# A change to a kernel

A Trainium2 kernel in Tile for eight cores. Each change is traced through the code before it is run; then its result is given, and at the end why.

## The inputs

From the reference program:

~~~python
D_MODEL = 1024
BATCH = 1
SEQ = 1024
DEPTH = 2
GRID_W = 64
CTX_LEN = 256
D_MIX = D_MODEL
D_RET = D_MIX // 2
D_RWKV = D_MIX - D_RET
HEAD_DIM = 64
N_RET_HEADS = D_RET // HEAD_DIM
N_RWKV_HEADS = D_RWKV // HEAD_DIM
RET_CHUNK = 128
LORA_W = 64
LORA_A = 64
SHIFT_K = 3
D_SHIFT = 3 * D_RWKV + LORA_W + LORA_A
D_IN = 4 * D_RET + D_SHIFT + D_RWKV
ROPE_BASE = 10000.0
NORM_EPS = 1e-6
RWKV_GN_EPS = 64e-5
IN_SPLITS = [D_RET, 2 * D_RET, 3 * D_RET, 4 * D_RET, 4 * D_RET + D_SHIFT]
RWKV_SPLITS = [D_RWKV, 2 * D_RWKV, 3 * D_RWKV, 3 * D_RWKV + LORA_W]
kernel_name = 'hymba_retention_rwkv7_prefix_dit'
~~~

The reference program's inputs, by name, type and shape, before any split over the cores:

~~~text
x: bfloat16 [1, 1024, 1024]
c: bfloat16 [1, 1024]
ctx: bfloat16 [1, 256, 1024]
c_ctx: bfloat16 [1024]
norm_w: bfloat16 [2, 1024]
w_mod: bfloat16 [2, 1024, 3072]
b_mod: bfloat16 [2, 3072]
w_in: bfloat16 [2, 1024, 4224]
ret_log_gamma: bfloat16 [2, 2, 8]
ret_norm_w: bfloat16 [2, 512]
rwkv_shift_w: bfloat16 [2, 3, 1664]
rwkv_w0: bfloat16 [2, 2, 512]
rwkv_w2: bfloat16 [2, 2, 64, 512]
rwkv_a0: bfloat16 [2, 2, 512]
rwkv_a2: bfloat16 [2, 2, 64, 512]
rwkv_k_k: bfloat16 [2, 512]
rwkv_k_a: bfloat16 [2, 512]
rwkv_r_k: bfloat16 [2, 8, 64]
rwkv_ln_w: bfloat16 [2, 512]
rwkv_ln_b: bfloat16 [2, 512]
w_out: bfloat16 [2, 1024, 1024]
final_norm_w: bfloat16 [1024]
~~~

## The kernel

This version passes the check below. Parts that the changes do not touch are left out, as marked.

~~~python
import math
import ml_dtypes
import numpy as np
import concourse.bass as bass
from concourse import mybir
from concourse.kernels.custom_comms.mesh import (
    tile_mesh_allgather_device,
    tile_mesh_alltoall_device,
)
BF = mybir.dt.bfloat16
F32 = mybir.dt.float32
ACT = mybir.ActivationFunctionType
OP = mybir.AluOpType
ALL = ("core_a", "core_b", "hbm")
GROUPS = [list(range(8))]
L = 2
NCH = 20
DECAY = -0.5 * math.exp(-0.5)
def input_shard_spec():
    return {
        "x": (None, ALL, None),
        "ctx": (None, ALL, None),
# ... lines 23 to 46 left out
    rot = np.zeros((128, 128))
# ... lines 48 to 57 left out
    def two(f, b=None):
        return np.concatenate([f, f if b is None else b], 0).astype(np.float64)
# ... lines 60 to 100 left out
    rope = np.stack([np.cos(ang), np.sin(ang)], 1).astype(ml_dtypes.bfloat16)
    return cst, off, fc, foff, rope
def kernel(tc, ins, outs):
# ... lines 104 to 113 left out
    ) as pa, tc.psum_pool(name="pb", bufs=2) as pb, tc.psum_pool(name="pz", bufs=2) as pz:
        def A(dt=F32):
            return pa.tile([128, 512 if dt == F32 else 1024], dt, name="A", tag="A")
        def B(dt=F32):
            return pb.tile([128, 512 if dt == F32 else 1024], dt, name="B", tag="B")
        def Zt():
            return pz.tile([128, 512], F32, name="Z", tag="Z")
        mm = nc.tensor.matmul
        V, S, G = nc.vector, nc.scalar, nc.gpsimd
        load = {"a": 0.0, "v": 0.0}
        box = {}
        def cost(e, n):
            load[e] += 60 + 1.04 * n if e == "v" else 80 + 0.83 * n
        def evac(o, i, n=512, e=None):
            if e is None:
                e = "a" if load["a"] <= load["v"] else "v"
            cost(e, n)
            if e == "a":
                return S.copy(o, i)
            return V.tensor_copy(o, i)
        def sync_after(a, b):
            tc.add_manual_dep(a.ins, b.ins.name, mybir.DependencyInfo(mybir.DependencyClass.Sync, mybir.DependencyReason.DATA), reason="order")
        def after(a, b):
            tc.add_manual_dep(a.ins, b.ins.name, mybir.DependencyInfo(mybir.DependencyClass.NoSync, mybir.DependencyReason.DATA), reason="order")
        cst = cp.tile([128, cst_np.shape[1]], BF, name="cst")
        r0t = cp.tile([30, 128], BF, name="r0t")
        rows = cp.tile([36, 128], BF, name="rows")
        crow = cp.tile([16, 128], BF, name="crow")
        wm = cp.tile([128, L, 8, 384], BF, name="wm", tag="wo")
        xs = cp.tile([128, 1024], BF, name="xs", tag="xs")
        cs_ = cp.tile([32, 1024], BF, name="cs_", tag="cs_")
        SD, GD, AD = nc.sync.dma_start, nc.gpsimd.dma_start, nc.scalar.dma_start
# ... lines 146 to 155 left out
        wi, wo = [None] * L, [None] * L
        blocks = {3: None, 2: (2048, 2560), 1: (1536, 3712), 4: (1024, 3072), 0: (0, 512)}
        def load_wi(l, js, dep=None):
            if wi[l] is None:
                wi[l] = cp.tile([128, 8, 640], BF, name=f"wi{l}", tag="wi")
            src = ins["w_in"][l, :, :].rearrange("(k p) n -> p k n", p=128)
            for j in js:
                if j == 3:
                    SD(out=wi[l][:, :, 384:512], in_=src[:, :, 3584:3712])
                    continue
                for h, base in enumerate(blocks[j]):
                    b = 128 * j + 64 * h
                    x = SD(out=wi[l][:, :, b : b + 64], in_=src[:, :, bass.ds(pid * 64 + base, 64)])
                    if dep is not None:
                        sync_after(x, dep)
        def load_wo(l, dep=None):
            wo[l] = cp.tile([128, 8, 1024], BF, name=f"wo{l}", tag="wo")
            for h in range(2):
                x = SD(out=wo[l][64 * h : 64 * h + 64],
                   in_=ins["w_out"][l, 512 * h : 512 * h + 512, :].rearrange("(r p) n -> p r n", p=64))
                if dep is not None:
                    sync_after(x, dep)
        V.memset(rows[:], 0.0)
        sw = ins["rwkv_shift_w"]
        def both(v, src):
            GD(out=rows[2 * v : 2 * v + 2, :].rearrange("p (d f) -> p d f", d=2),
               in_=src.unsqueeze(1).to_broadcast([2, 2, 64]))
        w2 = cp.tile([65, L, 128], BF, name="w2")
        xb = cp.tile([128, L, 128], BF, name="xb")
        lgb = cp.tile([128, 4], BF, name="lgb")
# ... lines 186 to 204 left out
        def C(k, p0=0, p1=128):
            return cst[p0:p1, CO[k][0] : CO[k][1]]
        ident = C("id")
        def const(v, name):
            t = cp.tile([128, 1], F32, name=name)
            V.memset(t[:], v)
            return t
# ... lines 212 to 215 left out
        one1 = cp.tile([128, 128], BF, name="one1")
        V.memset(one1[:], 1.0 / 1024)
        cth = cp.tile([16, 128], F32, name="cth")
        csl = cp.tile([16, 128], BF, name="csl")
        S.activation(cth[:], crow[:], ACT.Tanh, scale=0.5)
        ch_ = cp.tile([16, 128], F32, name="ch_")
# ... lines 222 to 225 left out
        cT = cp.tile([128, 16], BF, name="cT")
# ... lines 227 to 229 left out
        vec0 = cp.tile([128, 30], F32, name="vec0")
        V.tensor_copy(vec0[:], pst2[:, 0:30])
        md, scl, shb = [None] * L, [None] * L, [None] * L
        def adaln(l):
            mds = cp.tile([128, 3, 2], F32, name=f"mds{l}")
# ... lines 235 to 241 left out
            m = cp.tile([128, 8, 6], F32, name=f"md{l}")
# ... lines 243 to 246 left out
            scl[l] = cp.tile([128, 8, 2], F32, name=f"scl{l}")
# ... lines 248 to 250 left out
            shb[l] = cp.tile([128, 8, 2], BF, name=f"shb{l}")
            V.tensor_copy(shb[l][:], md[l][:, 0:8, :])
        adaln(0)
        xT = cp.tile([128, 8, 160], F32, name="xT")
        hsC = cp.tile([128, 8, 32], BF, name="hsC")
        hsA = cp.tile([128, 8, 64], BF, name="hsA")
        hsB = cp.tile([128, 8, 64], BF, name="hsB")
        hC = cp.tile([128, 8, 8, 32], BF, name="hC")
        hA = cp.tile([128, 8, 8, 64], BF, name="hA")
        hB = cp.tile([128, 8, 8, 64], BF, name="hB")
        rsx = cp.tile([128, 160], F32, name="rsx")
        b3 = cp.tile([128, 2], F32, name="b3")
        hx = cp.tile([128, 160], BF, name="hx")
        W = 1283
        xP = wp.tile([128, W], BF, name="xP")
        def new_u():
            box["u"] = wp.tile([128, 8, 160], F32, name="u", tag="KR")
            box["sqx"] = wp.tile([128, 8, 160], BF, name="sqx", tag="qk")
# ... lines 269 to 278 left out
        def lnexp():
            return S.preload_act_table_set("natural_log_exp_and_others")
        def warm(n, rhs):
            p = Zt()
            for _ in range(n):
                mm(p[:], lhsT=one1[:], rhs=rhs, start=True, stop=True)
        def norm_x(t0):
            p = B()
            for k in range(8):
                mm(p[:, t0:160], lhsT=one1[:], rhs=box["sqx"][:, k, t0:160], start=(k == 0), stop=(k == 7))
            S.activation(rsx[:, t0:160], p[:, t0:160], ACT.Ln, bias=eps6[:])
            S.activation(rsx[:, t0:160], rsx[:, t0:160], ACT.Exp, scale=-0.5)
        def gathers(*triples):
            with tc.collective(replica_groups=GROUPS, shared_outs=[o for o, _, _ in triples], sems=len(triples)) as cc:
                incs = [cc.remote_dma_broadcast_einops(o, i, remote_sem=sem, repeat=pat)
                        for (o, i, pat), sem in zip(triples, cc.sems)]
                for (o, _, _), inc, sem in zip(triples, incs, cc.sems):
                    cc.wait_inc(sem, inc, acquire=[o])
        def scale_u(l, j):
            S.mul(box["u"][:, j, 32:160], xT[:, j, 32:160], scl[l][:, j, 0:1])
            G.tensor_scalar(box["u"][:, j, 0:32], xT[:, j, 0:32], scl[l][:, j, 1:2], None, OP.mult)
        def norm_h(l):
            norm_x(0)
            if l == 0:
                x = V.tensor_tensor(box["u"][:], xT[:], rsx[:].unsqueeze(1).to_broadcast([128, 8, 160]), OP.mult)
                after(x, box["mds"])
            def mul(dst, a, b):
                if l == 0:
                    d = 1 if a == 0 else 0
                    return V.tensor_tensor(dst[:], box["u"][:, :, a:b], scl[l][:, :, d : d + 1].to_broadcast([128, 8, b - a]), OP.mult)
                return V.tensor_tensor(dst[:], box["u"][:, :, a:b], rsx[:, a:b].unsqueeze(1).to_broadcast([128, 8, b - a]), OP.mult)
# ... lines 310 to 335 left out
        fc = cp.tile([128, fc_np.shape[1]], BF, name="fc")
        late.append(SD(out=fc[:], in_=d_fc[:]))
        rope = cp.tile([128, 2, 1024], BF, name="rope")
        late.append(SD(out=rope[:], in_=d_rope[:]))
        late.append(SD(out=wm[:, 1], in_=ins["w_mod"][1, :, :].rearrange("(k p) n -> p k n", p=128)))
        def FC(k, p0=0, p1=128):
            return fc[p0:p1, FO[k][0] : FO[k][1]]
        dummy = cp.tile([128, 1], BF, name="dummy")
        gate_op = G.tensor_copy(dummy[:], hsB[:, 7, 63:64])
        rkP = wp.tile([128, W], BF, name="rkP")
        vP = wp.tile([128, W], BF, name="vP")
        addT = wp.tile([128, 1280], BF, name="addT")
        gate = wp.tile([128, 1280], BF, name="gate")
        txw = wp.tile([65, 1280], BF, name="txw")
        XTE = wp.tile([128, NCH, 80], BF, name="XTE")
        X2F = wp.tile([128, NCH, 80], BF, name="X2F")
        O1 = wp.tile([128, NCH, 64], BF, name="O1")
        O2 = wp.tile([128, NCH, 64], BF, name="O2")
        Y1 = wp.tile([128, NCH, 64], BF, name="Y1")
        ZN = wp.tile([128, NCH, 64], BF, name="ZN")
        mixT = wp.tile([128, 8, 160], BF, name="mixT")
        got = wp.tile([128, 8, 160], BF, name="got")
# ... lines 358 to 362 left out
        vec = cp.tile([128, 36], F32, name="vec")
        with tc.issue_after(last_h.ins):
            V.tensor_copy(vec[:], pst[:, 0:36])
        lg = cp.tile([128, 4], F32, name="lg")
        lgd = cp.tile([128, 2], F32, name="lgd")
        T = []
        def tables(l):
            t = {}
            def mk(name, shape, dt=BF):
                t[name] = cp.tile(shape, dt, name=f"{name}_{l}")
                return t[name]
            def v(i):
                return vec[:, 2 * i + l : 2 * i + l + 1]
            def vs(b, i):
                return vec[:, b + 3 * l + i : b + 3 * l + i + 1]
            drk, dx, dv = mk("drk", [128, 3, 128]), mk("dx", [128, 3, 128]), mk("dv", [128, 3, 128])
            hv = mk("hv", [128, 4], F32)
            X = V if l == 0 else G
# ... lines 381 to 394 left out
        with tc.issue_after(gate_op.ins), tc.issue_after(last_h.ins):
            G.memset(txw[64:65, :], 1.0)
            tables(0)
            G.tensor_copy(XTE[:, :, 64:80], C("e16").unsqueeze(1).to_broadcast([128, NCH, 16]))
            for t in (O1, O2, Y1):
                G.memset(t[:], 0.0)
            G.memset(addT[0:64, :], 0.0)
# ... lines 402 to 406 left out
        def ret_tables(l):
            t = T[l]
            def mk(name, shape, dt=BF):
                t[name] = cp.tile(shape, dt, name=f"{name}_{l}")
                return t[name]
            lf, lb = lg[:, 2 * l : 2 * l + 1], lg[:, 2 * l + 1 : 2 * l + 2]
            dm, d2 = mk("dm", [128, 128]), cp.tile([128, 2, 128], F32, name="d2", tag="d2")
            r = [S.activation(d2[:, 0], FC("relf"), ACT.Exp, scale=lf), S.activation(d2[:, 1], FC("relb"), ACT.Exp, scale=lb)]
            G.tensor_tensor(d2[:, 0], d2[:, 0], FC("mf"), OP.mult)
            G.tensor_tensor(d2[:, 1], d2[:, 1], FC("mb"), OP.mult)
            G.tensor_tensor(dm[:], d2[:, 0], d2[:, 1], OP.add)
            qd = mk("qd", [64, 2, 128])
            r.append(S.activation(qd[:, 0], FC("qf", 0, 64), ACT.Exp, scale=lf[0:64]))
            r.append(S.activation(qd[:, 1], FC("qb", 0, 64), ACT.Exp, scale=lb[0:64]))
            kd = mk("kd", [128, 2], F32)
            r.append(S.activation(kd[:, 0:1], FC("kf"), ACT.Exp, scale=lf))
            r.append(S.activation(kd[:, 1:2], FC("kb"), ACT.Exp, scale=lb))
            G.tensor_scalar(kd[:], kd[:], 0.125, None, OP.mult)
            cd = mk("cd", [128, 1], F32)
            r.append(S.activation(cd[:], FC("c"), ACT.Exp, scale=lgd[:, l : l + 1]))
            return r
        free = [f"s{i}" for i in range(16)]
        held = {}
        def flat(name):
            tag = free.pop(0)
            o = wp.tile([128, 1280], BF, name=name, tag=tag)
            held[name] = tag
            return o
        def mat(name):
            tag = free.pop(0)
            held[name] = tag
            return wp.tile([128, NCH, 64], BF, name=name, tag=tag)
        def drop(*names):
            for n in names:
                free.append(held.pop(n))
        SEGS = [(0, 256), (256, 512), (768, 512)]
        CG = [(0, 4), (4, 8), (12, 8)]
        def bc(k, n, w=64):
            return C(k).unsqueeze(1).to_broadcast([128, n, w])
        def chv(x):
            return x[:].rearrange("p (c t) -> p c t", t=64)
        def layer(l):
            t = T[l]
            last = l == L - 1
            def vv(i):
                return vec[:, 2 * i + l : 2 * i + l + 1]
            bia = wp.tile([128, 5, 2], F32, name="bia")
            def bias(j):
                p = B()
                for k in range(8):
                    mm(p[:, 0:2], lhsT=wi[l][:, k, j * 128 : j * 128 + 128], rhs=shb[l][:, k, :], start=(k == 0), stop=(k == 7))
                V.tensor_copy(bia[:, j], p[:, 0:2])
            def steps(j, fin, which=(0, 1, 2)):
                for i in which:
                    h, n = ((hC, 256), (hA, 512), (hB, 512))[i]
                    p = B()
                    for k in range(8):
                        mm(p[:, 0:n], lhsT=wi[l][:, k, j * 128 : j * 128 + 128], rhs=h[:, :, k, :],
                           start=(k == 0), stop=(k == 7))
                        if k == 7:
                            fin(i, p[:, 0:n].rearrange("p (r f) -> p r f", r=8), n,
                                bia[:, j, (1 if i == 0 else 0) : (2 if i == 0 else 1)])
                        yield
            def gemm(j, fin, which=(0, 1, 2)):
                for _ in steps(j, fin, which):
                    pass
            queue = []
            def fill(n):
                for _ in range(n):
                    while queue:
                        try:
                            next(queue[0])
                            break
                        except StopIteration:
                            queue.pop(0)
            def view(tile, i, c0, l0):
                if i == 0:
                    return tile[:, c0 : c0 + 256].rearrange("p (r f) -> p r f", r=8)
                return tile[:, l0 : l0 + 1024].rearrange("p (r f) -> p r f", r=8)[:, :, 64 * (i - 1) : 64 * i]
            def to_buf(dst, c0, l0, engs):
                def fin(i, p, n, b):
                    cost(engs[i], n)
                    if engs[i] == "v":
                        box["ev"] = V.tensor_scalar(view(dst, i, c0, l0), p, b, None, OP.add)
                    else:
                        box["ev"] = S.activation(view(dst, i, c0, l0), p, ACT.Identity, bias=b)
                return fin
            def convs(seg, *args):
                tok0, n = seg
                b = tok0 + (1 if tok0 < 256 else 2)
                for tap in range(3):
                    for ps, p0, lhs, c0, src, r0, rev in args:
                        w = src[r0 : r0 + 64, b + tap - 1 : b + tap - 1 + n].rearrange("p (c t) -> p c t", t=64)
                        if rev:
                            w = w[:, :, ::-1]
                        mm(ps[p0 : p0 + 64, 0:n], lhsT=lhs[r0 : r0 + 64, tap, c0 : c0 + 64], rhs=w,
                           start=(tap == 0), stop=(tap == 2))
            def prod(Lf, Rf, fin, n=64, add=None, f=()):
                groups = CG if n <= 64 else [(5 * i, 5) for i in range(4)] if n <= 100 else [(4 * i, 4) for i in range(5)]
                for gi, (c0, per) in enumerate(groups):
                    p = A()
                    if add is not None:
                        mm(p[:, 0 : per * n], lhsT=ident, rhs=add(c0, per), start=True, stop=False)
                    for i in range(per):
                        for d in range(2):
                            q = slice(64 * d, 64 * d + 64)
                            o = p[q, i * n : i * n + n]
                            rr = Rf(c0 + i, d, q)
                            if len(rr.shape) == 3:
                                o = o.rearrange("p (a b) -> p a b", a=rr.shape[1])
                            mm(o, lhsT=Lf(c0 + i, d, q), rhs=rr, start=add is None, stop=add is None or i == per - 1)
                    fin(c0, per, p[:, 0 : per * n].rearrange("p (c t) -> p c t", t=n))
                    fill(f[gi] if gi < len(f) else 0)
            def M(x):
                return lambda c, d, q: x[q, c]
            def into(o, e=None):
                return lambda c0, n, p: evac(o[:, c0 : c0 + n], p, 64 * n, e)
            def P(o, Lm, Rm, e=None):
                prod(M(Lm), M(Rm), into(o, e))
                return o
            def mask(o, k, sl=None):
                def fin(c0, n, p):
                    cost("v", 64 * n)
                    V.tensor_tensor(o[:, c0 : c0 + n], p, bc(k, n), OP.mult)
                return fin
            tanhs = []
            e1x = wp.tile([128, NCH, 65], BF, name="e1x", tag="e1x")
            V.memset(e1x[:, :, 0:1], 1.0)
            tha = flat("tha")
            for sg in SEGS:
                a, n = sg
                p, pa2 = A(), A()
                convs(sg, (p, 0, t["dx"], 0, xP, 0, False), (pa2, 0, t["dx"], 0, xP, 64, False),
                      (pa2, 64, t["dx"], 64, xP, 64, True))
                tanhs.append(S.activation(txw[0:64, a : a + n], p[0:64, 0:n], ACT.Tanh))
                tanhs.append(S.activation(tha[:, a : a + n], pa2[:, 0:n], ACT.Tanh, scale=0.5, bias=t["hv"][:, 2:3]))
            lw = flat("lw")[:].rearrange("p (a b) -> p a b", b=128)
            for a, n in SEGS:
                p = A()
                for i in range(n // 128):
                    mm(p[:, i * 128 : i * 128 + 128], lhsT=txw[:, a + i * 128 : a + i * 128 + 128], rhs=w2[:, l], start=True, stop=True)
                thz = wp.tile([128, 512], F32, name="thz", tag="f", bufs=3)
                tanhs.append(S.activation(thz[:, 0:n], p[:, 0:n], ACT.Tanh, scale=0.5))
                V.tensor_scalar(lw[:, a // 128 : (a + n) // 128].rearrange("p a b -> p (a b)"), thz[:, 0:n], 1.0, None, OP.add)
            bias(2)
            gemm(2, to_buf(rkP, 1, 258, "vvv"), (0,))
            if l == 0:
                load_wi(0, [1, 4, 0], dep=box["ev"])
            gemm(2, to_buf(rkP, 1, 258, "vvv"), (1, 2))
            if l == 0:
                for x in late:
                    sync_after(x, box["ev"])
            else:
                load_wo(l, dep=box["ev"])
            ei = flat("ei")
            pc_ = wp.tile([128, NCH], F32, name="pcd")
            for a, n in SEGS:
                p = A()
                for i in range(n // 128):
                    c = a // 128 + i
                    mm(p[0:64, i * 128 : i * 128 + 128], lhsT=lw[:, c, 0:64], rhs=C("tif"), start=True, stop=True)
                    mm(p[64:128, i * 128 : i * 128 + 128], lhsT=lw[:, c, 64:128], rhs=C("tib"), start=True, stop=True)
                pv = p[:, 0:n].rearrange("p (c t) -> p c t", t=64)
                cs = slice(a // 64, (a + n) // 64)
                tanhs.append(S.activation(e1x[:, cs, 1:65], pv, ACT.Exp, scale=DECAY))
                tanhs.append(S.activation(ei[:, a : a + n], p[:, 0:n], ACT.Exp, scale=-DECAY))
                tanhs.append(S.activation(pc_[:, cs], pv[:, :, 63], ACT.Exp, scale=DECAY))
            drop("lw")
            k2, r2 = flat("k2"), flat("r2")
            sq = flat("sq")
            for sg in SEGS:
                a, n = sg
                pk, pr = A(), A()
                convs(sg, (pk, 0, t["drk"], 0, rkP, 64, False), (pr, 64, t["drk"], 64, rkP, 0, True),
                      (pk, 64, t["drk"], 64, rkP, 64, True), (pr, 0, t["drk"], 0, rkP, 0, False))
                V.tensor_copy(k2[:, a : a + n], pk[:, 0:n])
                S.activation(sq[:, a : a + n], pk[:, 0:n], ACT.Square, scale=vv(1))
                evac(r2[:, a : a + n], pr[:, 0:n], n, "v" if a == 256 else "a")
            pl_ = lnexp()
            for x in tanhs:
                after(pl_, x)
            with tc.issue_after(pl_.ins):
                rn = flat("rn")
                for a, n in SEGS:
                    p = A()
                    mm(p[:, 0:n], lhsT=C("ob"), rhs=sq[:, a : a + n], start=True, stop=True)
                    lnt = wp.tile([128, 512], F32, name="lnt", tag="f", bufs=3)
                    S.activation(lnt[:, 0:n], p[:, 0:n], ACT.Ln, scale=float(2.0**20))
                    S.activation(rn[:, a : a + n], lnt[:, 0:n], ACT.Exp, scale=-0.5, bias=b10[:])
            bias(4)
            gemm(4, to_buf(vP, 1, 258, "aaa"))
            bias(0)
            bias(1)
            qk = wp.tile([128, 1280], BF, name="qk", tag="qk")
            gh = wp.tile([128, 1280], BF, name="gh")
            def fin_gate(i, p, n, b):
                c0, w = (0, 256) if i == 0 else (256 + 512 * (i - 1), 512)
                box["gl"] = S.activation(view(gh, i, 0, 256), p, ACT.Identity, bias=b)
            def silu(lo, hi):
                n = hi - lo
                gm = wp.tile([128, 512], BF, name="gm", tag="gm", bufs=2)
                e = wp.tile([128, 512], F32, name="ge", tag="f", bufs=3)
                G.tensor_scalar(gm[:, 0:n], gh[:, lo:hi], -80.0, None, OP.max)
                S.activation(e[:, 0:n], gm[:, 0:n], ACT.Exp, scale=-1.0)
                S.activation(e[:, 0:n], e[:, 0:n], ACT.Ln, bias=1.0)
                S.activation(gm[:, 0:n], e[:, 0:n], ACT.Exp, scale=-1.0)
                G.tensor_tensor(gate[:, lo:hi], gh[:, lo:hi], gm[:, 0:n], OP.mult)
            gemm(0, to_buf(qk, 0, 256, "aaa"), (0,))
            if not last:
                gemm(1, fin_gate, (0,))
            queue.append(steps(0, to_buf(qk, 0, 256, "aaa"), (1, 2)))
            queue.append(steps(1, fin_gate, (1, 2)))
            fill(4)
            vPr = wp.tile([64, W], BF, name="vPr", tag="vPr")
            G.tensor_copy(vPr[:], vP[64:128, ::-1])
            aa, kap = tha, rn
            V.tensor_scalar(aa[:], tha[:], 0.5, 0.5, OP.mult, OP.add)
            kt = mat("kt")
            km = kt[:].rearrange("p c t -> p (c t)")
            V.tensor_scalar(km, aa[:], vv(2), t["hv"][:, 3:4], OP.mult, OP.add)
            V.tensor_tensor(km, km, k2[:], OP.mult)
            KR = wp.tile([128, NCH, 2, 64], BF, name="KR", tag="KR")
# ... lines 629 to 631 left out
            for (a, n), (c0, nc_) in zip(SEGS, CG):
                s_ = slice(a, a + n)
                c_ = slice(c0, c0 + nc_)
                V.tensor_scalar(rn[:, s_], rn[:, s_], 1e12, vv(1), OP.min, OP.mult)
                V.tensor_tensor(kap[:, s_], rn[:, s_], k2[:, s_], OP.mult)
# ... lines 637 to 642 left out
            G.tensor_tensor(dg[:], bc("i2", NCH), pc_[:].unsqueeze(2).to_broadcast([128, NCH, 64]), OP.mult)
            rk = flat("rk")
            G.tensor_tensor(rk[0:64], r2[0:64], k2[0:64], OP.mult)
            drop("rn", "sq", "tha", "ei", "r2", "k2")
            if l == 0:
                with tc.issue_after(pl_.ins):
                    ret_tables(0)
                    ret_tables(1)
            def kr0(c, d, q):
                return KR[q, c, 0]
            def kr(c, d, q):
                return KR[q, c].rearrange("p a b -> p (a b)")
            load["a"] = load["v"] = 0.0
            XN, Ar = mat("XN"), mat("Ar")
            BT, HT = mat("BT"), mat("HT")
            XT = XTE[:, :, 0:64]
            BG = wp.tile([128, NCH, 2, 64], BF, name="BG")
            BH, GT = BG[:, :, 0, :], BG[:, :, 1, :]
            def fin_two(o1, m1, o2, m2):
                def fin(c0, n, p):
                    cost("v", 64 * n)
                    V.tensor_tensor(o1[:, c0 : c0 + n], p[:, :, 0:64], bc(m1, n), OP.mult)
                    evac(o2[:, c0 : c0 + n], p[:, :, 64:128], 64 * n, "a")
                    G.tensor_tensor(o2[:, c0 : c0 + n], o2[:, c0 : c0 + n], bc(m2, n), OP.mult)
                return fin
            def fin_a(c0, n, p):
                cost("v", 64 * n)
                V.tensor_tensor(XN[:, c0 : c0 + n], p, bc("mxn", n), OP.mult)
                evac(Ar[:, c0 : c0 + n], p, 64 * n, "a")
            def small(o):
                return lambda c0, n, p: evac(o[:, c0 : c0 + n], p, 16 * n)
            prod(kr0, M(bt), fin_a)
            prod(M(bt), kr, fin_two(XT, "mxt", GT, "mi"), n=128)
            S1 = wp.tile([128, NCH, 16], BF, name="S1")
            S2 = wp.tile([128, NCH, 16], BF, name="S2")
            S3 = wp.tile([128, NCH, 16], BF, name="S3")
            X2T, F1 = X2F[:, :, 0:64], X2F[:, :, 64:80]
            def fin_x2(c0, n, p):
                cost("v", 16 * n)
                evac(X2T[:, c0 : c0 + n], p[:, :, 0:64], 64 * n)
                V.tensor_tensor(F1[:, c0 : c0 + n], p[:, :, 64:80], bc("e16", n, 16), OP.add)
            X2N = P(mat("X2N"), XT, XN)
            prod(M(XN), M(XTE), fin_x2, n=80)
            drop("XN")
            G.tensor_tensor(O1[:].rearrange("p c (b w j) -> p c b w j", b=2, w=2)[:, :, :, 0, :],
                            Ar[:].rearrange("p c (b w j) -> p c b w j", b=2, w=2)[:, :, :, 0, :],
                            C("mo1").rearrange("p (b j) -> p b j", b=2).unsqueeze(1).to_broadcast([128, NCH, 2, 16]), OP.mult)
            G.tensor_tensor(O2[:, :, 0:32], Ar[:, :, 0:32], bc("mo2", NCH, 32), OP.mult)
            drop("Ar")
            V2 = mat("V2")
            KB = wp.tile([128, NCH, 128], BF, name="KB")
            def toks(src, dst):
                for c0, n in CG:
                    p = A()
                    for i in range(n):
                        for d in range(2):
                            q = slice(64 * d, 64 * d + 64)
                            mm(p[q, i * 64 : i * 64 + 64], lhsT=src(c0 + i, d, q), rhs=ident[q, q], start=True, stop=True)
                    evac(dst[:, c0 : c0 + n], p[:, 0 : 64 * n].rearrange("p (a b) -> p a b", b=64), 64 * n)
            X4N = P(mat("X4N"), X2T, X2N)
            prod(M(kt), kr, fin_two(BT, "ms", HT, "mi"), n=128)
            prod(M(X2N), M(F1), small(S1), n=16, add=lambda c0, n: F1[:, c0 : c0 + n], f=(1, 1, 1))
            drop("X2N")
            prod(M(X4N), M(S1), small(S2), n=16, add=lambda c0, n: S1[:, c0 : c0 + n], f=(1, 1, 1))
            prod(M(X4N), M(S2), small(S3), n=16, f=(1, 1, 1))
            T16T = mat("T16T")
            def fin_t16(c0, n, p):
                cost("v", 64 * n)
                V.tensor_tensor(T16T[:, c0 : c0 + n].rearrange("p c (b j) -> p c b j", b=4),
                                p.unsqueeze(2).to_broadcast([128, n, 4, 16]),
                                C("m16").rearrange("p (b j) -> p b j", b=4).unsqueeze(1).to_broadcast([128, n, 4, 16]), OP.mult)
            prod(M(X4N), M(S3), fin_t16, n=16, add=lambda c0, n: S2[:, c0 : c0 + n], f=(1, 1, 1))
            drop("X4N")
            T16N = mat("T16N")
            toks(M(T16T), T16N)
            for c0, n in CG:
                p = A()
                for i in range(n):
                    b = (c0 + i) * 64 + (1 if c0 < 4 else 2)
                    for tap in range(3):
                        mm(p[0:64, i * 64 : i * 64 + 64], lhsT=vP[64:128, b + tap - 1 : b + tap + 63],
                           rhs=t["dv"][64:128, tap, 0:64], start=(tap == 0), stop=(tap == 2))
                        s0 = W - 1 - (b + 62 + tap)
                        mm(p[64:128, i * 64 : i * 64 + 64], lhsT=vPr[0:64, s0 : s0 + 64],
                           rhs=t["dv"][0:64, tap, 0:64], start=(tap == 0), stop=(tap == 2))
                evac(V2[:, c0 : c0 + n].rearrange("p a b -> p (a b)"), p[:, 0 : 64 * n], 64 * n)
            toks(kr0, KB[:, :, 0:64])
            def odd(x):
                return lambda c, d, q: x[q, c].rearrange("p (b w j) -> p b w j", b=2, w=2)[:, :, 1, :]
            def odds(o):
                def fin(c0, n, p):
                    evac(o[:, c0 : c0 + n].rearrange("p c (b w j) -> p c b w j", b=2, w=2)[:, :, :, 1, :],
                         p.rearrange("p c (b j) -> p c b j", b=2), 32 * n)
                return fin
            prod(M(O1), odd(T16T), odds(Y1), n=32, f=(0, 1, 1))
            prod(M(BT), M(V2), lambda c0, n, p: evac(KB[:, c0 : c0 + n, 64:128], p, 64 * n))
            prod(M(T16N), odd(Y1), odds(T16T), n=32,
                 add=lambda c0, n: T16T[:, c0 : c0 + n].rearrange("p c (b w j) -> p c b w j", b=2, w=2)[:, :, :, 1, :], f=(0, 1, 1))
            prod(M(Y1), lambda c, d, q: T16N[q, c, 0:16], lambda c0, n, p: evac(T16N[:, c0 : c0 + n, 0:16], p, 16 * n),
                 n=16, add=lambda c0, n: T16N[:, c0 : c0 + n, 0:16], f=(1, 1, 1))
            Y2 = wp.tile([128, NCH, 32], BF, name="Y2")
            prod(M(O2), lambda c, d, q: T16T[q, c, 32:64], lambda c0, n, p: evac(Y2[:, c0 : c0 + n], p, 32 * n), n=32, f=(1, 1, 1))
            prod(M(T16N), M(Y2), lambda c0, n, p: evac(T16T[:, c0 : c0 + n, 32:64], p, 32 * n), n=32,
                 add=lambda c0, n: T16T[:, c0 : c0 + n, 32:64])
            fill(100)
            if l == 0:
                load_wi(1, [3, 2, 1, 4, 0])
            if not last:
                silu(0, 256)
            silu(256, 768)
            silu(768, 1280)
            KH = mat("KH")
            prod(M(bt), M(dg), into(BH))
            prod(M(kt), M(dg), into(KH))
            WU = wp.tile([128, NCH, 128], BF, name="WU")
            flip = [0]
            def fin_wu(c0, n, p):
                flip[0] ^= 1
                cost("v" if flip[0] else "a", 512)
                if flip[0]:
                    V.tensor_scalar(WU[:, c0 : c0 + n], p, -1.0, None, OP.mult)
                else:
                    S.mul(WU[:, c0 : c0 + n], p, -1.0)
            prod(M(T16T), M(KB), fin_wu, n=128)
            def wk(c, d, q):
                return WU[q, c, 0:64]
            t1 = flat("t1")[:, 0:1024]
            t2 = flat("t2")[:, 0:1024]
            G.tensor_tensor(t1, qk[:, 256:1280], rope[:, 0], OP.mult)
            for h in range(2):
                p = A()
                hs = slice(512 * h, 512 * h + 512)
                mm(p[:], lhsT=C("rot"), rhs=qk[:, 256 + 512 * h : 768 + 512 * h], start=True, stop=True)
                V.tensor_tensor(t2[:, hs], p[:], rope[:, 1, hs], OP.mult)
            qr = flat("qr")[0:64]
            kr_ = flat("kr")[0:64]
            G.tensor_copy(qr[:, 0:256], qk[0:64, 0:256])
            G.tensor_copy(kr_[:, 0:256], qk[64:128, 0:256])
            V.tensor_tensor(kr_[:, 256:1280], t1[64:128], t2[64:128], OP.add)
            V.tensor_tensor(qr[:, 256:1280], t1[0:64], t2[0:64], OP.add)
            drop("t1", "t2")
            kdt = flat("kdt")[:].rearrange("p (d a b) -> p d a b", d=2, a=10)
            vt = wp.tile([128, 10, 64], BF, name="vt")
            p = A(BF)
            for c in range(10):
                nc.tensor.transpose(p[:, c * 64 : c * 64 + 64], kr_[:, c * 128 : c * 128 + 128], ident[0:64, 0:64])
            for d in range(2):
                V.tensor_scalar(kdt[:, d].rearrange("p a b -> p (a b)"), p[:, 0:640], t["kd"][:, d : d + 1], None, OP.mult)
            p = A(BF)
            for c in range(10):
                b0 = c * 128 + (1 if c < 2 else 2)
                nc.tensor.transpose(p[:, c * 64 : c * 64 + 64], vP[0:64, b0 : b0 + 128], ident[0:64, 0:64])
            V.tensor_copy(vt[:].rearrange("p a b -> p (a b)"), p[:, 0:640])
            MT, QT = mat("MT"), mat("QT")
            for c0, per in [(4 * i, 4) for i in range(5)]:
                p = A()
                pv = p[:].rearrange("p (c a t) -> p c a t", a=2, t=64)
                cs = slice(c0, c0 + per)
                mm(pv[:, :, 0, :], lhsT=ident, rhs=dg[:, cs], start=True, stop=False)
                mm(pv[:, :, 1, :], lhsT=ident, rhs=KR[:, cs, 1, :], start=False, stop=False)
                for i in range(per):
                    for d in range(2):
                        q = slice(64 * d, 64 * d + 64)
                        mm(p[q, i * 128 : i * 128 + 128], lhsT=wk(c0 + i, d, q),
                           rhs=BG[q, c0 + i].rearrange("p a b -> p (a b)"), start=False, stop=(i == per - 1))
                evac(MT[:, cs], pv[:, :, 0, :], 256, "a")
                evac(QT[:, cs], pv[:, :, 1, :], 256, "v")
            drop("BT", "T16T", "T16N", "kt", "bt", "dg")
            order = [list(range(NCH)), [3, 2, 1, 0] + list(range(19, 3, -1))]
            Zh = wp.tile([128, NCH, 64], BF, name="Zh", tag="vPr")
            V.memset(Zh[:, 0], 0.0)
            for s in range(NCH - 1):
                o = Zt()
                for d in range(2):
                    c = order[d][s]
                    q = slice(64 * d, 64 * d + 64)
                    mm(o[q, 0:64], lhsT=KH[q, c], rhs=V2[q, c], start=True, stop=False)
                for d in range(2):
                    c = order[d][s]
                    q = slice(64 * d, 64 * d + 64)
                    mm(o[q, 0:64], lhsT=BH[q, c], rhs=WU[q, c, 64:128], start=False, stop=False)
                for d in range(2):
                    c = order[d][s]
                    q = slice(64 * d, 64 * d + 64)
                    mm(o[q, 0:64], lhsT=MT[q, c], rhs=Zh[q, s], start=False, stop=True)
                S.copy(Zh[:, s + 1], o[:, 0:64])
                for X, s0, s1 in ((V, 0, 4), (V, 4, 16), (V, 16, 20)):
                    if s + 1 == s1 - 1:
                        c0 = 0 if s0 == 0 else 24 - s1
                        X.tensor_copy(ZN[0:64, s0:s1], Zh[0:64, s0:s1])
                        X.tensor_copy(ZN[64:128, c0 : c0 + s1 - s0], Zh[64:128, s0:s1][:, ::-1])
            drop("MT", "KH")
            if l == 0:
                adaln(1)
                load_wo(0)
            rord = [list(range(10)), [1, 0] + list(range(9, 1, -1))]
            Ss = wp.tile([128, 10, 64], F32, name="Ss", tag="e1x")
            V.memset(Ss[:, 0], 0.0)
            for s0, ns in ((0, 8), (8, 1)):
                pu = A()
                for s in range(ns):
                    for d in range(2):
                        c = rord[d][s0 + s]
                        mm(pu[64 * d : 64 * d + 64, s * 64 : s * 64 + 64], lhsT=kdt[:, d, c], rhs=vt[:, c], start=True, stop=True)
                for s in range(ns):
                    V.scalar_tensor_tensor(Ss[:, s0 + s + 1], Ss[:, s0 + s], t["cd"][:], pu[:, s * 64 : s * 64 + 64], OP.mult, OP.add)
            Sn = wp.tile([128, 10, 64], BF, name="Sn")
            G.tensor_copy(Sn[0:64], Ss[0:64])
            G.tensor_copy(Sn[64:128, 0:2], Ss[64:128, 0:2][:, ::-1])
            G.tensor_copy(Sn[64:128, 2:10], Ss[64:128, 2:10][:, ::-1])
            sc = flat("sc")[:].rearrange("p (a b) -> p a b", b=128)
            for a, n in SEGS:
                p = A()
                cs = slice(a // 128, (a + n) // 128)
                for i in range(n // 128):
                    c = a // 128 + i
                    mm(p[:, i * 128 : i * 128 + 128], lhsT=kr_[:, c * 128 : c * 128 + 128], rhs=qr[:, c * 128 : c * 128 + 128],
                       start=True, stop=True)
                V.tensor_tensor(sc[:, cs], p[:, 0:n].rearrange("p (c t) -> p c t", t=128),
# ... lines 862 to 879 left out
            def groups(x, sl):
                return x[:].rearrange("p (g f) -> p g f", f=256)[:, sl]
            for pc3 in ([0], [2, 3], [1, 4]):
# ... lines 883 to 900 left out
                ysq = wp.tile([128, 512], BF, name="ysq", tag="ysq", bufs=2)
# ... lines 902 to 905 left out
                rs = wp.tile([128, 512], F32, name="rs", tag="f", bufs=3)
                S.activation(rs[:, 0:n], pn[:, 0:n], ACT.Ln, bias=epsm[:])
                S.activation(rs[:, 0:n], rs[:, 0:n], ACT.Exp, scale=-0.5)
                yb = wp.tile([128, 512], BF, name="yb", tag="yb", bufs=2)
# ... lines 910 to 925 left out
            if last:
                fin = cp.tile([128, 8, 128], BF, name="fin", tag="xs")
# ... lines 928 to 948 left out
        rst = cp.tile([128, 1], F32, name="rst")
        S.activation(rst[:], p[:, 0:1], ACT.Ln, bias=eps6[:])
        S.activation(rst[:], rst[:], ACT.Exp, scale=-0.5)
        ot = cp.tile([128, 1024], BF, name="ot", tag="cs_")
        S.mul(ot[:, 0:512], box["pf"][0][:, 0:512], rst[:])
        V.tensor_scalar(ot[:, 512:1024], box["pf"][1][:, 0:512], rst[:], None, OP.mult)
        every = cp.tile([128, 8, 1024], BF, name="every", tag="wo")
# ... lines 956 to 958 left out
~~~

## The check

Each version is built for the chip and then run in the instruction-level simulator with its race detector on. The run must end, and the outputs must be finite and agree with the reference within bounds. A version can fail by a data race, a semaphore race, a deadlock, NaN or inf, wrong values, a read of memory that it has not written, or a refusal by the build. The simulator fills memory that was never written with NaN and refuses most reads of bytes that still belong to an earlier tile. Tile gives a tile its slot at its first write; tiles of one tag take their slots in the order in which the code first writes them, while other ready work may be reordered; a deadlock over slots is found when the kernel is built.

## Change 1, to the kernel above

~~~diff
--- before.py
+++ after.py
@@ -461,8 +461,10 @@
                     h, n = ((hC, 256), (hA, 512), (hB, 512))[i]
                     p = B()
                     for k in range(8):
-                        mm(p[:, 0:n], lhsT=wi[l][:, k, j * 128 : j * 128 + 128], rhs=h[:, :, k, :],
-                           start=(k == 0), stop=(k == 7))
+                        x = mm(p[:, 0:n], lhsT=wi[l][:, k, j * 128 : j * 128 + 128], rhs=h[:, :, k, :],
+                               start=(k == 0), stop=(k == 7))
+                        if box.get("pin") is not None:
+                            after(x, box["pin"])
                         if k == 7:
                             fin(i, p[:, 0:n].rearrange("p (r f) -> p r f", r=8), n,
                                 bia[:, j, (1 if i == 0 else 0) : (2 if i == 0 else 1)])
@@ -471,7 +473,8 @@
                 for _ in steps(j, fin, which):
                     pass
             queue = []
-            def fill(n):
+            def fill(n, pin=None):
+                box["pin"] = pin
                 for _ in range(n):
                     while queue:
                         try:
@@ -479,6 +482,7 @@
                             break
                         except StopIteration:
                             queue.pop(0)
+                box["pin"] = None
             def view(tile, i, c0, l0):
                 if i == 0:
                     return tile[:, c0 : c0 + 256].rearrange("p (r f) -> p r f", r=8)
@@ -514,9 +518,9 @@
                             rr = Rf(c0 + i, d, q)
                             if len(rr.shape) == 3:
                                 o = o.rearrange("p (a b) -> p a b", a=rr.shape[1])
-                            mm(o, lhsT=Lf(c0 + i, d, q), rhs=rr, start=add is None, stop=add is None or i == per - 1)
+                            x = mm(o, lhsT=Lf(c0 + i, d, q), rhs=rr, start=add is None, stop=add is None or i == per - 1)
                     fin(c0, per, p[:, 0 : per * n].rearrange("p (c t) -> p c t", t=n))
-                    fill(f[gi] if gi < len(f) else 0)
+                    fill(f[gi] if gi < len(f) else 0, x)
             def M(x):
                 return lambda c, d, q: x[q, c]
             def into(o, e=None):
@@ -593,8 +597,6 @@
                     lnt = wp.tile([128, 512], F32, name="lnt", tag="f", bufs=3)
                     S.activation(lnt[:, 0:n], p[:, 0:n], ACT.Ln, scale=float(2.0**20))
                     S.activation(rn[:, a : a + n], lnt[:, 0:n], ACT.Exp, scale=-0.5, bias=b10[:])
-            bias(4)
-            gemm(4, to_buf(vP, 1, 258, "aaa"))
             bias(0)
             bias(1)
             qk = wp.tile([128, 1280], BF, name="qk", tag="qk")
@@ -607,15 +609,17 @@
                 gm = wp.tile([128, 512], BF, name="gm", tag="gm", bufs=2)
                 e = wp.tile([128, 512], F32, name="ge", tag="f", bufs=3)
                 G.tensor_scalar(gm[:, 0:n], gh[:, lo:hi], -80.0, None, OP.max)
+                cost("a", 3 * n + 200)
                 S.activation(e[:, 0:n], gm[:, 0:n], ACT.Exp, scale=-1.0)
                 S.activation(e[:, 0:n], e[:, 0:n], ACT.Ln, bias=1.0)
                 S.activation(gm[:, 0:n], e[:, 0:n], ACT.Exp, scale=-1.0)
                 G.tensor_tensor(gate[:, lo:hi], gh[:, lo:hi], gm[:, 0:n], OP.mult)
+            gemm(1, fin_gate, (1, 2) if last else (0, 1, 2))
+            bias(4)
+            gemm(4, to_buf(vP, 1, 258, "aaa"), (0,))
             gemm(0, to_buf(qk, 0, 256, "aaa"), (0,))
-            if not last:
-                gemm(1, fin_gate, (0,))
+            queue.append(steps(4, to_buf(vP, 1, 258, "aaa"), (1, 2)))
             queue.append(steps(0, to_buf(qk, 0, 256, "aaa"), (1, 2)))
-            queue.append(steps(1, fin_gate, (1, 2)))
             fill(4)
             vPr = wp.tile([64, W], BF, name="vPr", tag="vPr")
             G.tensor_copy(vPr[:], vP[64:128, ::-1])
@@ -673,6 +677,10 @@
                 return lambda c0, n, p: evac(o[:, c0 : c0 + n], p, 16 * n)
             prod(kr0, M(bt), fin_a)
             prod(M(bt), kr, fin_two(XT, "mxt", GT, "mi"), n=128)
+            if not last:
+                silu(0, 256)
+            silu(256, 768)
+            silu(768, 1280)
             S1 = wp.tile([128, NCH, 16], BF, name="S1")
             S2 = wp.tile([128, NCH, 16], BF, name="S2")
             S3 = wp.tile([128, NCH, 16], BF, name="S3")
@@ -701,20 +709,23 @@
                     evac(dst[:, c0 : c0 + n], p[:, 0 : 64 * n].rearrange("p (a b) -> p a b", b=64), 64 * n)
             X4N = P(mat("X4N"), X2T, X2N)
             prod(M(kt), kr, fin_two(BT, "ms", HT, "mi"), n=128)
-            prod(M(X2N), M(F1), small(S1), n=16, add=lambda c0, n: F1[:, c0 : c0 + n], f=(1, 1, 1))
+            prod(M(X2N), M(F1), small(S1), n=16, add=lambda c0, n: F1[:, c0 : c0 + n], f=(1, 1, 2))
             drop("X2N")
-            prod(M(X4N), M(S1), small(S2), n=16, add=lambda c0, n: S1[:, c0 : c0 + n], f=(1, 1, 1))
-            prod(M(X4N), M(S2), small(S3), n=16, f=(1, 1, 1))
+            prod(M(X4N), M(S1), small(S2), n=16, add=lambda c0, n: S1[:, c0 : c0 + n], f=(1, 1, 2))
+            prod(M(X4N), M(S2), small(S3), n=16, f=(0, 1, 1))
             T16T = mat("T16T")
             def fin_t16(c0, n, p):
                 cost("v", 64 * n)
                 V.tensor_tensor(T16T[:, c0 : c0 + n].rearrange("p c (b j) -> p c b j", b=4),
                                 p.unsqueeze(2).to_broadcast([128, n, 4, 16]),
                                 C("m16").rearrange("p (b j) -> p b j", b=4).unsqueeze(1).to_broadcast([128, n, 4, 16]), OP.mult)
-            prod(M(X4N), M(S3), fin_t16, n=16, add=lambda c0, n: S2[:, c0 : c0 + n], f=(1, 1, 1))
+            prod(M(X4N), M(S3), fin_t16, n=16, add=lambda c0, n: S2[:, c0 : c0 + n], f=(0, 1, 1))
             drop("X4N")
             T16N = mat("T16N")
             toks(M(T16T), T16N)
+            box["pin"] = None
+            vPr = wp.tile([64, W], BF, name="vPr", tag="vPr")
+            G.tensor_copy(vPr[:], vP[64:128, ::-1])
             for c0, n in CG:
                 p = A()
                 for i in range(n):
@@ -734,12 +745,12 @@
                     evac(o[:, c0 : c0 + n].rearrange("p c (b w j) -> p c b w j", b=2, w=2)[:, :, :, 1, :],
                          p.rearrange("p c (b j) -> p c b j", b=2), 32 * n)
                 return fin
-            prod(M(O1), odd(T16T), odds(Y1), n=32, f=(0, 1, 1))
+            prod(M(O1), odd(T16T), odds(Y1), n=32, f=(1, 2, 2))
             prod(M(BT), M(V2), lambda c0, n, p: evac(KB[:, c0 : c0 + n, 64:128], p, 64 * n))
             prod(M(T16N), odd(Y1), odds(T16T), n=32,
-                 add=lambda c0, n: T16T[:, c0 : c0 + n].rearrange("p c (b w j) -> p c b w j", b=2, w=2)[:, :, :, 1, :], f=(0, 1, 1))
+                 add=lambda c0, n: T16T[:, c0 : c0 + n].rearrange("p c (b w j) -> p c b w j", b=2, w=2)[:, :, :, 1, :], f=(1, 2, 2))
             prod(M(Y1), lambda c, d, q: T16N[q, c, 0:16], lambda c0, n, p: evac(T16N[:, c0 : c0 + n, 0:16], p, 16 * n),
-                 n=16, add=lambda c0, n: T16N[:, c0 : c0 + n, 0:16], f=(1, 1, 1))
+                 n=16, add=lambda c0, n: T16N[:, c0 : c0 + n, 0:16], f=(1, 2, 2))
             Y2 = wp.tile([128, NCH, 32], BF, name="Y2")
             prod(M(O2), lambda c, d, q: T16T[q, c, 32:64], lambda c0, n, p: evac(Y2[:, c0 : c0 + n], p, 32 * n), n=32, f=(1, 1, 1))
             prod(M(T16N), M(Y2), lambda c0, n, p: evac(T16T[:, c0 : c0 + n, 32:64], p, 32 * n), n=32,
@@ -747,10 +758,34 @@
             fill(100)
             if l == 0:
                 load_wi(1, [3, 2, 1, 4, 0])
-            if not last:
-                silu(0, 256)
-            silu(256, 768)
-            silu(768, 1280)
+            t1 = flat("t1")[:, 0:1024]
+            t2 = flat("t2")[:, 0:1024]
+            G.tensor_tensor(t1, qk[:, 256:1280], rope[:, 0], OP.mult)
+            for h in range(2):
+                p = A()
+                hs = slice(512 * h, 512 * h + 512)
+                mm(p[:], lhsT=C("rot"), rhs=qk[:, 256 + 512 * h : 768 + 512 * h], start=True, stop=True)
+                evac(t2[:, hs], p[:], 512, "a")
+                G.tensor_tensor(t2[:, hs], t2[:, hs], rope[:, 1, hs], OP.mult)
+            qr = flat("qr")[0:64]
+            kr_ = flat("kr")[0:64]
+            G.tensor_copy(qr[:, 0:256], qk[0:64, 0:256])
+            G.tensor_copy(kr_[:, 0:256], qk[64:128, 0:256])
+            G.tensor_tensor(kr_[:, 256:1280], t1[64:128], t2[64:128], OP.add)
+            G.tensor_tensor(qr[:, 256:1280], t1[0:64], t2[0:64], OP.add)
+            drop("t1", "t2")
+            kdt = flat("kdt")[:].rearrange("p (d a b) -> p d a b", d=2, a=10)
+            vt = wp.tile([128, 10, 64], BF, name="vt")
+            p = A(BF)
+            for c in range(10):
+                nc.tensor.transpose(p[:, c * 64 : c * 64 + 64], kr_[:, c * 128 : c * 128 + 128], ident[0:64, 0:64])
+            for d in range(2):
+                S.mul(kdt[:, d].rearrange("p a b -> p (a b)"), p[:, 0:640], t["kd"][:, d : d + 1])
+            p = A(BF)
+            for c in range(10):
+                b0 = c * 128 + (1 if c < 2 else 2)
+                nc.tensor.transpose(p[:, c * 64 : c * 64 + 64], vP[0:64, b0 : b0 + 128], ident[0:64, 0:64])
+            evac(vt[:].rearrange("p a b -> p (a b)"), p[:, 0:640], 640, "a")
             KH = mat("KH")
             prod(M(bt), M(dg), into(BH))
             prod(M(kt), M(dg), into(KH))
@@ -766,33 +801,6 @@
             prod(M(T16T), M(KB), fin_wu, n=128)
             def wk(c, d, q):
                 return WU[q, c, 0:64]
-            t1 = flat("t1")[:, 0:1024]
-            t2 = flat("t2")[:, 0:1024]
-            G.tensor_tensor(t1, qk[:, 256:1280], rope[:, 0], OP.mult)
-            for h in range(2):
-                p = A()
-                hs = slice(512 * h, 512 * h + 512)
-                mm(p[:], lhsT=C("rot"), rhs=qk[:, 256 + 512 * h : 768 + 512 * h], start=True, stop=True)
-                V.tensor_tensor(t2[:, hs], p[:], rope[:, 1, hs], OP.mult)
-            qr = flat("qr")[0:64]
-            kr_ = flat("kr")[0:64]
-            G.tensor_copy(qr[:, 0:256], qk[0:64, 0:256])
-            G.tensor_copy(kr_[:, 0:256], qk[64:128, 0:256])
-            V.tensor_tensor(kr_[:, 256:1280], t1[64:128], t2[64:128], OP.add)
-            V.tensor_tensor(qr[:, 256:1280], t1[0:64], t2[0:64], OP.add)
-            drop("t1", "t2")
-            kdt = flat("kdt")[:].rearrange("p (d a b) -> p d a b", d=2, a=10)
-            vt = wp.tile([128, 10, 64], BF, name="vt")
-            p = A(BF)
-            for c in range(10):
-                nc.tensor.transpose(p[:, c * 64 : c * 64 + 64], kr_[:, c * 128 : c * 128 + 128], ident[0:64, 0:64])
-            for d in range(2):
-                V.tensor_scalar(kdt[:, d].rearrange("p a b -> p (a b)"), p[:, 0:640], t["kd"][:, d : d + 1], None, OP.mult)
-            p = A(BF)
-            for c in range(10):
-                b0 = c * 128 + (1 if c < 2 else 2)
-                nc.tensor.transpose(p[:, c * 64 : c * 64 + 64], vP[0:64, b0 : b0 + 128], ident[0:64, 0:64])
-            V.tensor_copy(vt[:].rearrange("p a b -> p (a b)"), p[:, 0:640])
             MT, QT = mat("MT"), mat("QT")
             for c0, per in [(4 * i, 4) for i in range(5)]:
                 p = A()
~~~

### Trace

1. The diff, hunk by hunk.
   - `steps`: each matmul is kept as `x`. If `box["pin"]` is set, `after(x, box["pin"])` is added. It touches the B pool.
   - `fill`: takes `pin`, sets `box["pin"]`, and resets it to None at the end.
   - `prod`: keeps its last matmul as `x` and hands it to `fill`.
   - `bias(4)` and the full `gemm(4, ...)` are removed from before `bias(0)`.
   - `silu`: gains a `cost` line.
   - Projections: block 1 is computed at once. `bias(4)` and block 4 part 0 follow, then block 0 part 0. The queue is now block 4 parts 1 and 2, then block 0 parts 1 and 2, with `fill(4)` as before. The `vPr` tile and its copy stay as context lines.
   - `silu` calls move up behind the second `prod`.
   - `f=` tuples change, and a second `vPr` tile with a copy is added behind `toks(M(T16T), T16N)`.
   - The rope, `kdt` and `vt` block moves before `KH`. Some of its work goes to GpSimd and ScalarE.

2. Pin direction. `after(pl_, x)` in the passing code puts the table preload behind the tanhs, so the first argument comes later. `after(x, box["pin"])` puts a queued matmul behind an already emitted `prod` matmul. Does this close a cycle? Both are TensorE instructions and the edge follows emission order. In `prod`, `x` is assigned in the inner loop before `fill(..., x)`. With `gemm` the pin is None, since `fill` clears it. No cycle arises.

3. Step granularity. `yield` sits inside `for k in range(8)`, so one `next` is one matmul, and `fin` runs in the trip with k = 7. A part is 8 trips. Block 4 parts 1 and 2 are 16 trips, and block 0 parts 1 and 2 are another 16.

4. Trips before the new `vPr`. `fill(4)` gives 4. S1 with (1, 1, 2) gives 4, S2 gives 4, S3 with (0, 1, 1) gives 2, and T16T gives 2. The total is 4 + 12 = 16. The 16th `next` runs k = 7 of part 2 and its `fin`, so `vP` is fully emitted before the second `G.tensor_copy(vPr[:], vP[64:128, ::-1])`. The V2 loop rebinds to that tile. The second copy reads complete data.

5. What does the first copy read? It stands directly behind `fill(4)`. By then block 4 has had `gemm(4, ..., (0,))`, plus 4 of the 8 matmuls of part 1. No `fin` of part 1 or 2 has been emitted. The `view` bounds are these: part 0 writes `tile[:, 1:257]`; part 1 writes columns 258 to 1281 in runs of 64 at r·128 + 0; part 2 writes the other halves. The copy reads `vP[64:128, ::-1]`, all 1283 columns.

6. Layer 0 for those columns. `vP = wp.tile([128, W], BF, name="vP")` is allocated once before the layers. The printed code writes it only in `to_buf(vP, 1, 258, "aaa")`. Before the change, the full `gemm(4)` stood above the copy, so parts 1 and 2 were already written. Now columns 258 to 1281 of partitions 64 to 127 have had no printed write when the copy is emitted. Dependencies follow emission order: the later part 1 and 2 evacuations become writes after this read, so they wait for the copy instead of the copy waiting for them. The unwritten read is therefore ordered in, on every schedule.

7. Could a left-out line write them? Lines 402 to 406 stand among memsets and may write the padding columns 0, 257 and 1282, which the convolutions need as zeros. Whether they cover the whole tile cannot be seen. Nothing printed needs more than the padding.

8. Does it matter that the first `vPr` is dead? The name is rebound before the V2 matmuls, so its bytes reach no output. In layer 1 the copy would read layer 0's values, which are written. The check nonetheless counts a read of unwritten memory as a failure, and in layer 0 the instruction executes such a read. The slot itself is fine: tag `vPr` passes from the first copy to the second tile, then to `Zh`.

9. Moved `silu`. It reads `gh` columns 0:256, 256:768 and 768:1280. `gemm(1, fin_gate, (0, 1, 2))` writes them all. In the last layer, part 0 is skipped and so is `silu(0, 256)`. The columns match.

10. Remaining fills. Block 0 has 16 trips left. The O1 product takes 5, the T16N product 5, the Y1 product 5, Y2 the last one, and `fill(100)` catches any rest. `qk` is complete before the moved rope block reads `qk[:, 256:1280]`.

11. Tags in the moved block. Taking `kt`, `bt`, `dg` and `rk` as held, the count after T16N is 9. `t1` and `t2` make 11, and `qr` and `kr` 13. The drop leaves 11; `kdt` makes 12, `KH` 13, and `MT` and `QT` 15, within 16 names. Each reused tag comes from a tile whose last reader is already emitted, such as X4N or Ar. The `sN` tags give no slot cycle.

12. Engine legality. `evac(t2[:, hs], p[:], 512, "a")` is a ScalarE read of PSUM. The GpSimd multiply that follows has SBUF operands only, which respects the Trainium skill's PSUM rule that GpSimd has no port there. `G.tensor_tensor(kr_[:, 256:1280], t1[64:128], t2[64:128], OP.add)` has both inputs starting at partition 64. Its output starts at 0, the same shift as the existing `G.tensor_copy(kr_[:, 0:256], qk[64:128, 0:256])`. Consecutive GpSimd instructions do not order the Q7 cores against each other, as the skill's GPSIMD page warns, but Tile emits waits for tracked dependencies. `S.mul` takes the FP32 `t["kd"]` column as a per-partition scale and reads a bfloat16 PSUM tile, which is allowed at element alignment. `kd` is written in `ret_tables`, called earlier in layer 0.

13. Weighing. Races, slots, counts and operands close. What remains is the first `vPr` copy, left in place while the projection that fills `vP` moved behind it. It reads 1024 columns on 64 partitions that no printed line has written in layer 0. Only a hidden full memset of `vP`, or leniency towards a dead NaN copy, would spare it. The forecast is a refused read of unwritten memory, with a NaN report as the lesser alternative.

Verdict before the run: it reads memory that it has not written, or goes out of bounds (chance of passing: 17 in 100).

### Result

The version read memory that it had not written, or went out of bounds.

~~~text
concourse.bass_interp.WorkerFailure: Worker process crashed during simulation: 1 (exit code 1), 2 (exit code 1), 3 (exit code 1), 4 (exit code 1), 5 (exit code 1), 6 (exit code 1), 7 (exit code 1), 8 (exit code 1)
Worker 1 raised RuntimeError: Attempt to read data for sbuf tensor vP_351 (id: 47) accessed memory that's partially uninitialized
(The other workers' errors are in this exception's `raised`, and on stderr.)
~~~

## Trying a fix

Steps 5 and 6 found this fault: the message's `vP_351` is the tile `vP`, "partially uninitialized" at the first `vPr` copy on all eight workers. Since the second copy serves the V2 loop, the leftover tile and copy behind `fill(4)` must go.

~~~diff
--- before.py
+++ after.py
@@ -622,6 +622,4 @@
             queue.append(steps(0, to_buf(qk, 0, 256, "aaa"), (1, 2)))
             fill(4)
-            vPr = wp.tile([64, W], BF, name="vPr", tag="vPr")
-            G.tensor_copy(vPr[:], vP[64:128, ::-1])
             aa, kap = tha, rn
             V.tensor_scalar(aa[:], tha[:], 0.5, 0.5, OP.mult, OP.add)
~~~

The remaining copy follows the 16th queue trip, so parts 1 and 2 are evacuated before it; the padding columns were already readable in the passing version. The other printed `vP` readers, the V2 matmuls and the `vt` transposes, come later still. Tag `vPr` then passes straight to `Zh`. The build already succeeded; what weighs against is a value fault or race in the moved rope or `silu` code that the early stop hid. Chance of passing: 88 in 100.

The patched version passed the check.

The message prints only worker 1's error and names no instruction, so neither the first `vPr` copy nor the same fault on all eight workers can be read from it. The passing run, which differs by that tile and copy alone, confirms that the early read was the fault and that the moved rope block and the rest of the change pass beside it; the patched version was not run on a chip. The patch cures the fault by removing a copy whose result nothing read. It adds no order and gives up no part of the change. The printed code shows no other read of the queued columns of `vP` above their evacuation.

## Why change 1 failed

The rule that a `tensor_copy` may not read unwritten bytes is the simulator's, and it holds even for a result that is never used. Before the change, the full `gemm(4, ...)` stood above the copy and protected it. On a chip the copied bytes reach no output, because `vPr` is rebound before the V2 matmuls read it, so by the code only the checker objects (not run).

The trace in hindsight. The forecast was right, and steps 5 and 6 decided it. The recount of trips holds: 16 before the second copy and 16 after it (5 + 5 + 5 + 1).

Step 7 left open whether the left-out lines 402 to 406 clear all of `vP`; the refused read settles that they do not. Step 13's doubt about leniency towards a dead copy is settled too: the checker refuses it.

Step 11's count of 15 out of 16 names rests on an assumed set of held tags. The patched version keeps the rest of the change, so the conclusions on pins, `silu`, tags and engines stand in the simulator, though no run tested them one by one.

To carry over. When a projection is split and its later parts are queued, look for every read of a queued part's columns, whole-tile or not, that still stands above the trip that evacuates that part. When a copy is duplicated to a later place, the early one can be left reading unwritten columns, even if its result is never used.
